# A change to a kernel

A Trainium2 kernel in raw Bass. Each change is traced through the code before it is run; then its result is given, and at the end why.

## The inputs

From the reference program:

~~~python
D_MODEL = 1024
BATCH = 1
SEQ = 512
DEPTH = 2
DEC_BATCH = 1
DEC_SEQ = 64
PAST_LEN = 256
CHUNK = 64
Q_BLOCK = 128
N_HEADS = 8
Q_LORA = 256
KV_LORA = 128
NOPE_DIM = 64
ROPE_DIM = 32
V_DIM = 64
QK_DIM = NOPE_DIM + ROPE_DIM
ATTN_W = N_HEADS * V_DIM
POOL_W = D_MODEL - ATTN_W
POOL_WINDOWS = (2, 4, 8, 16)
POOL_GROUPS = len(POOL_WINDOWS)
POOL_GC = POOL_W // POOL_GROUPS
POOL_HIST = max(POOL_WINDOWS) - 1
IN_W = Q_LORA + KV_LORA + ROPE_DIM + POOL_W
MIX_W = ATTN_W + POOL_W
D_FF = 128 * ((8 * D_MODEL // 3 + 127) // 128)
N_EXPERTS = 8
TOP_K = 2
D_EXPERT = D_FF // 2
N_DENSE = (DEPTH + 1) // 2
N_MOE = DEPTH // 2
ROPE_THETA = 10000.0
EPS = 1e-6
ATTN_SCALE = QK_DIM ** -0.5
NEG_INF = -1e30
kernel_name = 'hymba_mla_pool_stream_step'
~~~

The reference program's inputs, by name, type and shape:

~~~text
x_prompt: float32 [1, 512, 1024]
x_sample: float32 [1, 64, 1024]
c_prompt: float32 [1, 1024]
c_sample: float32 [1, 1024]
cache_ckv: float32 [2, 1, 256, 128]
cache_krope: float32 [2, 1, 256, 32]
state_pool: float32 [2, 1, 15, 512]
g_mix: float32 [2, 1024]
g_ffn: float32 [2, 1024]
w_ada: float32 [2, 1024, 6144]
b_ada: float32 [2, 6144]
w_in: float32 [2, 1024, 928]
g_q_lat: float32 [2, 256]
g_kv_lat: float32 [2, 128]
w_uq: float32 [2, 256, 768]
w_ukv: float32 [2, 128, 1024]
g_qn_nope: float32 [2, 64]
g_qn_rope: float32 [2, 32]
g_kn_nope: float32 [2, 64]
g_kn_rope: float32 [2, 32]
w_pool: float32 [2, 4, 128, 128]
pool_scale: float32 [2, 512]
w_out: float32 [2, 1024, 1024]
w_ffn_gate: float32 [1, 1024, 2816]
w_ffn_up: float32 [1, 1024, 2816]
w_ffn_down: float32 [1, 2816, 1024]
w_router: float32 [1, 1024, 8]
b_router: float32 [1, 8]
w_exp_gate: float32 [1, 8, 1024, 1408]
w_exp_up: float32 [1, 8, 1024, 1408]
w_exp_down: float32 [1, 8, 1408, 1024]
~~~

## The kernel

This version passes the check below. Parts that the changes do not touch are left out, as marked.

~~~python
from contextlib import ExitStack
import concourse.bass as bass
from concourse import mybir
ALU = mybir.AluOpType
ACT = mybir.ActivationFunctionType
F32 = mybir.dt.float32
U32 = mybir.dt.uint32
F32R = mybir.dt.float32r
AX = mybir.AxisListType
P = 128
D = 1024
KD = D // P
T_P, T_S = 512, 64
T = T_P + T_S
HALF = T // 2
DEPTH = 2
PAST = 256
CHUNK = 64
NH = 8
Q_LORA, KV_LORA = 256, 128
NOPE, ROPE, VD = 64, 32, 64
QK = NOPE + ROPE
# ... lines 23 to 30 left out
GRP_T = 3
# ... lines 32 to 43 left out
SCALE = QK ** -0.5
NEG = -1e30
TILES = [(t * P, min(P, T - t * P)) for t in range((T + P - 1) // P)]
KEYS = T_P + PAST + T_S
KTILES = [(t * P, min(P, KEYS - t * P)) for t in range((KEYS + P - 1) // P)]
NT, NKT = len(TILES), len(KTILES)
EXT = HIST + T_P + HIST + T_S
S_AT = HIST + T_P
SLOTS = 5
SLOT = 2 * KF * P
ADA_W = 256
ADA_PARTS = KD // 2
ADA_JOBS = 6 * DEPTH
EXP_N = KF + KD // 2
# ... lines 58 to 64 stand in the diff
def unit_rows(u):
    w, c, j = EXPERT_UNITS[u]
    return (4, W_GU[c]) if w != "d" else (4 if j < 2 else 3, W_DN)
UNIT_COLS = [unit_rows(u)[0] * unit_rows(u)[1] for u in range(UNITS_G)]
UNIT_AT = [sum(UNIT_COLS[:u]) for u in range(UNITS_G)]
PAIR_AT = {5: 0, 7: 1, 9: 2, 11: 3, 13: 4, 14: 5}
ROWS_AT = {15: 0, 16: 1, 17: 2}
def ada_slot(n):
    return n % SLOTS if n < 2 * ADA_PARTS else 1 + n % 2 if n < 20 else 1 + n % 3 if n < 30 else 1 + (n + 1) % 4
CHUNKS = [("ada", n, ada_slot(n)) for n in range(2 * ADA_PARTS)]
CHUNKS += [("u0", 0, 3), ("u1", 0, 4), ("q", 0, 0)]
CHUNKS += [("ada", n, ada_slot(n)) for n in range(2 * ADA_PARTS, ADA_JOBS * ADA_PARTS)]
CHUNKS += [("o0", 0, 0), ("o1", 0, 2), ("o2", 0, 3), ("o3", 0, 4)]
CHUNKS += [("dense", e * EXP_N + c, (1, 0, 2, 3, 4)[c % SLOTS]) for e in range(N_DENSE_PARTS) for c in range(EXP_N)]
CHUNKS += [("t0", 1, 1), ("t1", 1, 0), ("u0", 1, 2), ("u1", 1, 3), ("q", 1, 4), ("o0", 1, 1), ("o1", 1, 0), ("o2", 1, 2), ("o3", 1, 3)]
SLOT_OF = {(kind, n): s for kind, n, s in CHUNKS}
FILL_OF = {(kind, n): [x[2] for x in CHUNKS[:i + 1]].count(s) for i, (kind, n, s) in enumerate(CHUNKS)}
PREVIOUS = {(kind, n): next(((k, m) for k, m, r in reversed(CHUNKS[:i]) if r == s), None) for i, (kind, n, s) in enumerate(CHUNKS)}
# ... lines 83 to 86 left out
PLACES += [("a", u) for u in range(len(UNITS)) if u % 4 < 3]
# ... lines 88 to 91 left out
U_PARTS = [(0, KD)] + [(i, n) for i, halves in enumerate((2, 2, 1, 2, 1, 2, 1), 1) for n in [KD // halves] * halves]
U_AT = {j: (i, [p for p, _ in U_PARTS[:j]].count(i) * n, n) for j, (i, n) in enumerate(U_PARTS)}
U_COPIES = (1, 2, 1, 2, 1, 2, 1, 2)
DIFF_AT = {u: b for b, u in enumerate((8, 14, 20, 26))}
ADA_AT = {step: [e for e, at in zip(EVENTS, STEPS) if at == step] for step in STEPS}
def build(nc, d, o):
    with ExitStack() as ctx:
        def sb(name, shape, dt=F32):
            return ctx.enter_context(nc.sbuf_tensor(name, shape, dt))
        def sem(name):
            return ctx.enter_context(nc.semaphore(name))
        PS = ctx.enter_context(nc.psum_tensor("PS", [P, 8, 512], F32))
# ... lines 104 to 114 left out
        ident = sb("ident", [P, P])
# ... lines 116 to 142 left out
        before = sb("before", [P, P])
# ... lines 144 to 153 left out
        def msb(name, shape, dt=F32):
            return mixer_only.enter_context(nc.sbuf_tensor(name, shape, dt))
        work = msb("work", [P, NH * (T + KEYS) + NKT * 512])
        qT = work[0:QKM, 0:NH * T].rearrange("p (h t) -> p h t", h=NH)
        kT = work[0:QKM, NH * T:NH * (T + KEYS)].rearrange("p (h t) -> p h t", h=NH)
        V = work[:, NH * (T + KEYS):].rearrange("p (t n) -> p t n", t=NKT)
        wr = work[:, V_END:V_END + KD * 32].rearrange("p (k n) -> p k n", k=KD)
        found0 = work[:, V_END + KD * 32:V_END + KD * 32 + GRP_T * NT * P].rearrange("p (g t n) -> p g t n", g=GRP_T, t=NT)
        w_lat = work[:, NH * (T + KEYS):NH * (T + KEYS) + KD * LAT]
        qlT = msb("qlT", [P, 2, T])
        ckvT = msb("ckvT", [P, KEYS])
        uE = msb("uE", [P, POOL_G, EXT])
        win = msb("win", [P, 2, EXT])
        rstd = msb("rstd", [P, T])
        tok = msb("tok", [P, 2, NH * QK])
        sq = msb("sq", [P, 2, NH * QK])
        ropeA = msb("ropeA", [P, NH, ROPE])
        ropeB = msb("ropeB", [P, NH, ROPE])
        ropeX = msb("ropeX", [P, NH, ROPE])
# ... lines 173 to 182 stand in the diff
        bada = msb("bada", [P, DEPTH, 48])
        wpool = msb("wpool", [P, POOL_G * P])
        cT = msb("cT", [P, KD, 2])
        mixer_only.close()
        dense_only = ctx.enter_context(ExitStack())
        def dsb(name, shape):
            return dense_only.enter_context(nc.sbuf_tensor(name, shape, F32R))
        h_hi, h_lo = dsb("h_hi", [P, KD, T]), dsb("h_lo", [P, KD, T])
        dw_hi, dw_lo = dsb("dw_hi", [P, 2, D]), dsb("dw_lo", [P, 2, D])
        mid_hi, mid_lo = dsb("mid_hi", [P, KF, T]), dsb("mid_lo", [P, KF, T])
        dw3_hi, dw3_lo = [v[:, KF - 2:KF, :].rearrange("p k t -> p (k t)")[:, 0:D] for v in (mid_hi, mid_lo)]
        sg, mid = hT[:, 0:2, :], hT[:, 2:4, :]
        sqx_d, rstd_d = hT[:, 4:6, :], hT[:, 6, :]
# ... lines 196 to 211 left out
        const_in, x_in = sem("const_in"), sem("x_in")
        past_in = sem("past_in")
        out_sem = sem("stored")
        slot_full = [sem(f"slot_full{i}") for i in range(SLOTS)]
        expert_full = [sem(f"expert_full{i}") for i in range(MOE_SLOTS)]
        setup = sem("setup")
        gains_set = sem("gains_set")
        silu_c = sem("silu_c")
        ada_done, row_done, modT_done, mod_done, amod_done = sem("ada_done"), sem("row_done"), sem("modT_done"), sem("mod_done"), sem("amod_done")
        lat_in, mod_in = [sem("lat_in0"), sem("lat_in1")], sem("mod_in")
        c_in, c_cleared, wpool_in = sem("c_in"), sem("c_cleared"), sem("wpool_in")
        tab_done = sem("tab_done")
        squared, ssum_done, ms_done, rms_done, hn_done = sem("squared"), sem("ssum_done"), sem("ms_done"), sem("rms_done"), sem("hn_done")
        rinv_done, rb_done = sem("rinv_done"), sem("rb_done")
        h_prompt, h_sample = sem("h_prompt"), sem("h_sample")
        z_done, z_stat, zn_done, lat_T, lat_done = sem("z_done"), sem("z_stat"), sem("zn_done"), sem("lat_T"), sem("lat_done")
        kr_done = sem("kr_done")
        u_done, u_copied, win_done, d_done, pool_done, pool_copied = (
            sem("u_done"), sem("u_copied"), sem("win_done"), sem("d_done"), sem("pool_done"), sem("pool_copied"))
# ... lines 231 to 239 stand in the diff
            sem("silu_done"), sem("mid_done"), sem("acc_done"))
        h_split_hi, h_split_lo, dw_split_hi, dw_split_lo, mid_split_hi, mid_split_lo, dense_unit = (
            sem("h_split_hi"), sem("h_split_lo"), sem("dw_split_hi"), sem("dw_split_lo"), sem("mid_split_hi"), sem("mid_split_lo"),
            sem("dense_unit"))
        lg_done, top_done, tw_done, picked_done, rank_done, pos_done, tab_ready = (
            sem("lg_done"), sem("top_done"), sem("tw_done"), sem("picked_done"), sem("rank_done"), sem("pos_done"), sem("tab_ready"))
        rows_T, rows_copied, rows_stored, scattered, list_in = (
            sem("rows_T"), sem("rows_copied"), sem("rows_stored"), sem("scattered"), sem("list_in"))
        wr_in, lg_copied, found0_done, list0_done, tok0_done = (
            sem("wr_in"), sem("lg_copied"), sem("found0_done"), sem("list0_done"), sem("tok0_done"))
        zero_set, y_cleared, first_in = sem("zero_set"), sem("y_cleared"), [sem(f"first_in{t}") for t in range(GRP_T)]
        gathered, gtok_done, g_T, g_hi, g_lo = sem("gathered"), sem("gtok_done"), sem("g_T"), sem("g_hi"), sem("g_lo")
        hi_done, lo_done, unit_done = sem("hi_done"), sem("lo_done"), sem("unit_done")
        gsilu, gmid, m_T, m_hi, m_lo, y_copied, y_stored = (
            sem("gsilu"), sem("gmid"), sem("m_T"), sem("m_hi"), sem("m_lo"), sem("y_copied"), sem("y_stored"))
        back_in, weighed, back_T, added = [sem(f"back_in{t}") for t in range(NT)], sem("weighed"), sem("back_T"), sem("added")
        act_chain, dve_chain, pool_chain = sem("act_chain"), sem("dve_chain"), sem("pool_chain")
        PARTS = N_DENSE_PARTS
        row_dst = nc.dram_tensor("h_rows", (T, D), F32, kind="Internal").ap()
        y_dst = nc.dram_tensor("y_slots", ((N_LIST - 1) * GRP, D), F32, kind="Internal").ap()
# ... lines 260 to 269 left out
        U_BANK, Q_BANK, O_BANK, POOL_BANK = 6, (2, 0), (5, 6), (1, 2, 0, 7)
# ... lines 271 to 276 left out
            def step(self, ins):
                ins.then_inc(self.s, 1)
                self.n += 1
            def sync(self):
                self.eng.wait_ge(self.s, self.n)
        @block.sync
        def _(sp):
# ... lines 284 to 297 left out
            def fill(kind, n, src, width):
# ... lines 299 to 301 left out
                sp.dma_start(ring[:, s_, 0:width], src).then_inc(slot_full[s_], 16)
            def fill_ada(n):
                fill("ada", n, d["ada"][n // ADA_PARTS, n % ADA_PARTS], 2 * D)
            def fill_projections(l):
# ... lines 306 to 310 left out
                fill("q", l, d["w_q"][l], 2 * NH * QK + 2 * 512)
# ... lines 312 to 322 left out
            sp.dma_start(ident[:], d["ident"]).then_inc(c_in, 16)
            for n in range(SLOTS):
                fill_ada(n)
            for dst, src in ((bada, "b_ada"), (gmix, "g_norm")):
                sp.dma_start(dst[:], d[src]).then_inc(mod_in, 16)
# ... lines 328 to 332 left out
            for dst, src in ((cs, "cs"), (ptab, "ptab"), (glat, "g_lat"), (pscale, "pool_scale"), (iota8, "iota8"), (before, "before"),
                             (econst, "econst"), (tok_id, "tok_id"), (tok_u, "tok_u"), (fold, "fold"), (iota, "iota")):
                sp.dma_start(dst[:], d[src]).then_inc(const_in, 16)
# ... lines 336 to 345 left out
            sp.dma_start(work[QK:QKM, 0:NH * (T + KEYS)], d["chunk_mask"]).then_inc(mask_in, 16)
# ... lines 347 to 364 left out
            sp.dma_start(work[QK:QKM, 0:NH * (T + KEYS)], d["chunk_mask"]).then_inc(mask_in, 16)
# ... lines 366 to 372 left out
            sp.dma_start(y_dst.rearrange("(p g) (h n) -> p (g h) n", p=P, h=8),
                         zeros[:].unsqueeze(1).to_broadcast([P, 8 * (N_LIST - 1) * GRP_T, D // 8])).then_inc(y_cleared, 16)
            sp.wait_ge(y_done, KD + 1)
            sp.dma_start(wr, d["w_router"]).then_inc(wr_in, 16)
            def expert_unit(e, u, split):
# ... lines 378 to 380 left out
                if isinstance(e, int):
                    src = d["e_w"][e, a * P:(a + w) * P].rearrange("(p n) -> p n", p=P)
                else:
                    src = d["e_w"][bass.ds(e, 1), a * P:(a + w) * P].rearrange("a (p n) -> (a p) n", p=P)
                sp.dma_start(expert_ring[:, u % MOE_SLOTS, 0:w], src).then_inc(expert_full[u % MOE_SLOTS], 16)
            for u in range(MOE_SLOTS):
                if u == 4:
                    for t, (at, n) in enumerate(TILES):
# ... lines 389 to 411 left out
            for t, (at, n) in enumerate(TILES):
# ... lines 413 to 416 left out
        def _(pe):
# ... lines 418 to 420 left out
            def rms_sum(n):
# ... lines 422 to 429 left out
                for t in range(NORM_N):
                    at = t % 3 * NORM_T
                    mm = pe.matmul(PS[:, 6 + t // 3, at:at + NORM_T], rms[:, 1, t:t + 1].to_broadcast([NORM_T, P]), ident[0:NORM_T, 0:NORM_T],
                                   start=True, stop=True)
                mm.then_inc(rb_done, 1)
            def ada_turn(job):
                pe.wait_ge(row_done, job + 1)
                for b in range(2):
                    mm = pe.transpose(PS[:, 7, (2 + b) * P:(3 + b) * P], modrow[:, b * P:(b + 1) * P], ident[:])
# ... lines 439 to 458 left out
            def mixer(l):
                def latents(t):
                    at, n = TILES[t]
# ... lines 462 to 477 left out
                def latents_turn(t):
                    at, n = TILES[t]
# ... lines 480 to 482 left out
                    for b in range(3):
                        mm = pe.transpose(PS[:, 2 + t % 2, b * P:b * P + n], tok[0:n, t % 2, b * P:(b + 1) * P], ident[0:n, 0:n])
# ... lines 485 to 504 left out
                wq = ring[:, s, 0:2 * NH * QK].rearrange("p (k n) -> p k n", k=2)
                wk = ring[:, s, 2 * NH * QK:2 * NH * QK + 1024]
# ... lines 507 to 509 left out
                def project(j):
# ... lines 511 to 515 left out
                    if j < NT:
                        at, n = TILES[j]
# ... lines 518 to 526 left out
                def heads_turn(j):
                    at, n = TILES[j] if j < NT else KTILES[j - NT]
# ... lines 529 to 531 left out
                    for h in range(2):
# ... lines 533 to 535 left out
                        for q in range(4):
                            c = 4 * h + q
                            mm = pe.transpose(PS[0:QK, 4 + half_ % 2, q * P:q * P + n], tok[0:n, j % 2, c * QK:(c + 1) * QK], ident[0:n, 0:n])
# ... lines 539 to 550 left out
                def pool_groups(i):
                    b, h = i // 2, i % 2
                    pe.wait_ge(d_done, POOL_G * l + b + 1)
                    if i == 0:
                        pe.wait_ge(exp_done, U * (l + 1))
# ... lines 556 to 559 left out
                    pe.matmul(PS[:, POOL_BANK[i % 4], 0:HALF], wpool[:, b * P:(b + 1) * P], dT[:, b, h * HALF:(h + 1) * HALF],
                              start=True, stop=True).then_inc(pool_done, 1)
                U = len(UNITS)
                pe.wait_ge(mask_in, 16 * (l + 1))
                pe.wait_ge(v_copied, NKT * (l + 1))
                def scores(u):
                    i, h = UNITS[u]
                    at, n = TILES[i]
                    k0, nk = (0, at + P) if i < 4 else (T_P, PAST + T_S)
                    if u >= S_BUF:
                        pe.wait_ge(exp_done, U * l + u - S_BUF + 1)
                    pe.matmul(PS[0:n, u % S_BUF, 0:nk], qT[:, h, at:at + n], kT[:, h, k0:k0 + nk], start=True, stop=True).then_inc(s_done, 1)
                def key_blocks(i):
                    return [(b, b, P) for b in range(i + 1)] if i < 4 else [(b, 4 + b, KTILES[4 + b][1]) for b in range(3)]
# ... lines 574 to 616 stand in the diff
                    if m >= 3:
                        pe.wait_ge(x_done, KD * l + m - 2)
                    for h in range(2):
                        for q in range(KD):
                            k = (q + 4) % KD
                            if m == 0 and h == 0 and q == 4:
                                pe.wait_ge(o_copied, NT * (l + 1))
                            mm = pe.matmul(PS[:, 2 * (m % 3) + h, 0:HALF], ring[:, s, (m % 2) * D + k * P:(m % 2) * D + (k + 1) * P],
                                           hT[:, k, h * HALF:(h + 1) * HALF], start=(q == 0), stop=(q == KD - 1))
                    mm.then_inc(y_done, 1)
            def ffn(l):
                def products(g, bank, h, q, k, a_hi, a_lo, n):
                    W_hi, W_lo = [v[:, q * P:(q + 1) * P] for v in dense_buffers(g)]
                    hi, lo = a_hi[:, k, h * HALF:(h + 1) * HALF], a_lo[:, k, h * HALF:(h + 1) * HALF]
                    for t, (w_, x_) in enumerate(((W_hi, hi), (W_hi, lo), (W_lo, hi))):
# ... lines 632 to 641 left out
                for e in range(N_DENSE_PARTS):
                    for u in range(2 if e == 0 else 0, DENSE_UNITS):
# ... lines 644 to 662 left out
                        for h in range(2):
                            for q, k in enumerate(ks):
                                mm = products(g, bank, h, q, k, a_hi, a_lo, n)
                        mm.then_inc(dense_unit, 1)
            def turn_rows():
                def turn_row(t, k):
                    at, n = TILES[t]
                    b = ROW_BANK[t]
                    return pe.transpose(PS[0:n, b + k // 4, (k % 4) * P:(k % 4 + 1) * P], hT[:, k, at:at + n], ident[:])
# ... lines 672 to 698 left out
                for t, (at, n) in enumerate(TILES):
# ... lines 700 to 712 left out
            def turn_first(t):
# ... lines 714 to 716 left out
                for k in range(KD):
                    mm = pe.transpose(PS[:, FIRST_BANK[t] + k // 4, (k % 4) * P:(k % 4 + 1) * P], hg[:, t, k * P:(k + 1) * P], ident[:])
                mm.then_inc(g_T, 1)
            def turn_group(i, t):
                pe.wait_ge(gathered, i * 16 * GRP_T)
                pe.wait_ge(g_lo, i * GRP_T + t)
                for k in range(KD):
                    mm = pe.transpose(PS[:, 6 + k // 4, (k % 4) * P:(k % 4 + 1) * P], hg[:, t, k * P:(k + 1) * P], ident[:])
                mm.then_inc(g_T, 1)
            def group(i):
                n = pe.value_load(tab[0:1, bass.ds(i, 1)], min_val=1, max_val=GRP_T)
                def turn_pair(t, q):
                    for f in range(2 * q, min(2 * q + 2, KF)):
                        c, b = f // 4, f % 4
                        mm = pe.transpose(PS[:, 6 + f % 2, t * P:(t + 1) * P], mg[:, c % 2, t, b * P:(b + 1) * P], ident[:])
                    return mm
                for u, (w, c, j) in enumerate(EXPERT_UNITS):
# ... lines 734 to 757 left out
                    def body(t):
# ... lines 759 to 764 left out
                        for q in range(rows):
# ... lines 766 to 768 left out
                            for r, (x_, w_) in enumerate(((hi, W_hi), (hi, W_lo), (lo, W_hi))):
# ... lines 770 to 775 left out
            def experts():
# ... lines 777 to 789 left out
                for t, (at, n) in enumerate(TILES):
# ... lines 791 to 813 left out
        def _(act):
# ... lines 815 to 849 left out
            def norm(n):
# ... lines 851 to 854 left out
                act.activation(rms[:, 0, :], PS[0:NORM_T, 6, 0:NORM_N], ACT.Sqrt, bias=eps[0:NORM_T, :], scale=1.0 / D).then_inc(rms_done, 1)
                act.wait_ge(mod_done, 6 * l + 3 * which + 2)
                act.wait_ge(amod_done, n + 1)
                for k in range(KD):
                    act.wait_ge(hn_done, KD * n + k + 1)
                    act.activation(hT[:, k, 0:T_P], hT[:, k, 0:T_P], ACT.Identity, bias=mod[:, l, 24 * which + k, 0:1],
                                   scale=amod[:, l, which, k, 0:1]).then_inc(h_prompt, 1)
# ... lines 862 to 877 left out
            def mixer(l):
                for t, (at, n) in enumerate(TILES):
# ... lines 880 to 883 left out
                    for j, (c0, w) in enumerate(((0, Q_LORA), (Q_LORA, KV_LORA), (Q_LORA + KV_LORA, ROPE))):
                        chain.step(act.activation(sq[0:n, b, c0:c0 + w], PS[0:n, b, c0:c0 + w], ACT.Square,
                                                  scale=float(w) ** -0.5, accum_out=stat[0:n, b, j:j + 1]))
# ... lines 887 to 905 left out
                for j in range(QKT):
                    n = TILES[j][1] if j < NT else KTILES[j - NT][1]
# ... lines 908 to 914 left out
                    else:
                        act.activation(sq[0:n, j % 2, 0:512], PS[0:n, b0, :], ACT.Square).then_inc(qk_sq, 1)
                        act.copy(V[0:n, j - NT, :], PS[0:n, b0 + 1, :]).then_inc(v_copied, 1)
                    act.wait_ge(qk_sum, QKT * l + j + 1)
                    chain.step(act.activation(rst[0:n, j % 2, 0:8], stat[0:n, j % 2, 0:8], ACT.Sqrt, bias=eps[0:n, :], scale=1.0 / NOPE))
                    act.activation(rst[0:n, j % 2, 8:16], stat[0:n, j % 2, 8:16], ACT.Sqrt, bias=eps[0:n, :],
                                   scale=1.0 / ROPE).then_inc(qk_rms, 1)
                    ada_here(l, "q", j)
                    if j in U_AT and j and sum(U_AT[j][1:]) == KD:
                        pool_rows(U_AT[j][0])
                    if j >= 1:
                        heads_out(l, j - 1)
                    ada_here(l, "r", j)
                heads_out(l, QKT - 1)
                def pool_groups(i):
                    b, h = i // 2, i % 2
                    act.wait_ge(pool_done, 2 * POOL_G * l + i + 1)
                    act.activation(hT[:, 4 + b, h * HALF:(h + 1) * HALF], PS[:, POOL_BANK[i % 4], 0:HALF], ACT.Copy,
                                   scale=pscale[:, l, b:b + 1]).then_inc(pool_copied, 1)
# ... lines 934 to 941 stand in the diff
                    nk = at + P if i < 4 else PAST + T_S
                    act.wait_ge(max_done, U * l + u + 1)
# ... lines 944 to 955 stand in the diff
            def latents_out(l, t):
                at, n = TILES[t]
                kat = at if t < 4 else T_P + PAST
                act.wait_ge(lat_T, NT * l + t + 1)
                for b in range(2):
                    chain.step(act.activation(qlT[:, b, at:at + n], PS[:, 2 + t % 2, b * P:b * P + n], ACT.Copy, scale=glat[:, l, b:b + 1]))
                if l == 1 and t == 0:
                    act.wait_ge(out_sem, 16 * 6)
                act.activation(ckvT[:, kat:kat + n], PS[:, 2 + t % 2, 2 * P:2 * P + n], ACT.Copy, scale=glat[:, l, 2:3]).then_inc(lat_done, 1)
            def heads_out(l, j):
                at, n = TILES[j] if j < NT else KTILES[j - NT]
                dst = (qT if j < NT else kT)[0:QK, :, at:at + n]
                for h in range(2):
                    act.wait_ge(qk_T, 2 * (QKT * l + j) + h + 1)
                    src = PS[0:QK, 4 + (2 * j + h) % 2, :].rearrange("p (b t) -> p b t", b=4)[:, :, 0:n]
                    act.activation(dst[:, 4 * h:4 * h + 4, :], src, ACT.Copy,
                                   scale=g96[:, l, (0 if j < NT else 1):(1 if j < NT else 2)]).then_inc(qk_copied, 1)
# ... lines 973 to 1032 left out
            def experts():
                act.wait_ge(lg_done, 1)
                act.copy(rstd[:, 0:HALF], PS[:, 0, 0:HALF]).then_inc(lg_copied, 1)
                for t, (at, n) in enumerate(TILES):
# ... lines 1037 to 1069 left out
        def _(dve):
# ... lines 1071 to 1093 left out
            def norm(n):
                dve.wait_ge(rms_done, n + 1)
                dve.reciprocal(rms[:, 1, :], rms[:, 0, :]).then_inc(rinv_done, 1)
                dve.wait_ge(rb_done, n + 1)
                for k in range(KD):
                    dve.tensor_tensor(hT[:, k, :].rearrange("p (h t) -> p h t", h=2), x[:, k, :].rearrange("p (h t) -> p h t", h=2),
                                      PS[:, 6:8, 0:HALF], ALU.mult).then_inc(hn_done, 1)
# ... lines 1101 to 1105 left out
            def modulation(job):
                l, v = job // 6, job % 6
                dve.wait_ge(modT_done, job + 1)
                dve.tensor_tensor(mod[:, l, 8 * v:8 * v + 8, :].rearrange("p (j b) c -> p j b c", b=2),
                                  PS[:, 7, 2 * P:4 * P].rearrange("p (b j x) -> p j b x", b=2, j=4)[:, :, :, 0:2],
                                  bada[:, l, 8 * v:8 * v + 8].rearrange("p (j b) -> p j b", b=2).unsqueeze(3).to_broadcast([P, 4, 2, 2]),
                                  ALU.add).then_inc(mod_done, 1)
                if v % 3 == 1:
                    dve.wait_ge(mod_done, job + 1)
                    dve.scalar_tensor_tensor(out=amod[:, l, v // 3], in0=mod[:, l, 8 * v:8 * v + 8, :], scalar=1.0,
                                             in1=gmix[:, l, v // 3, :].unsqueeze(2).to_broadcast([P, KD, 2]),
                                             op0=ALU.add, op1=ALU.mult).then_inc(amod_done, 1)
# ... lines 1118 to 1122 left out
            def add_gated(bank, l, m, gate, last_sem):
                for h, c0, c1, a, cond in ((0, 0, HALF, 0, 0), (1, 0, T_P - HALF, HALF, 0), (1, T_P - HALF, HALF, T_P, 1)):
                    w = x[:, m, a:a + c1 - c0]
                    ins = dve.scalar_tensor_tensor(out=w, in0=PS[:, bank + h, c0:c1], scalar=mod[:, l, gate + m, cond:cond + 1],
                                                   in1=w, op0=ALU.mult, op1=ALU.add)
                ins.then_inc(last_sem, 1)
            def rotate(dst, src, tab, t, n, heads):
                cos = tab[0:n, 0, t, :].unsqueeze(1).to_broadcast([n, heads, ROPE])
                sin = tab[0:n, 1, t, :].unsqueeze(1).to_broadcast([n, heads, ROPE])
                hr = ROPE // 2
                A, B = ropeA[0:n, 0:heads, :], ropeB[0:n, 0:heads, :]
                chain.step(dve.tensor_tensor(A, src, cos, ALU.mult))
                chain.step(dve.tensor_tensor(B[:, :, 0:hr], src[:, :, hr:ROPE], sin[:, :, 0:hr], ALU.mult))
                chain.step(dve.tensor_tensor(B[:, :, hr:ROPE], src[:, :, 0:hr], sin[:, :, hr:ROPE], ALU.mult))
                chain.sync()
                return dve.tensor_tensor(dst, A, B, ALU.add)
            def mixer(l):
                for t, (at, n) in enumerate(TILES):
                    b = t % 2
                    dve.wait_ge(z_stat, NT * l + t + 1)
                    chain.step(dve.reciprocal(rst[0:n, b, 0:3], rst[0:n, b, 0:3]))
# ... lines 1144 to 1146 left out
                    chain.step(dve.tensor_scalar(tok[0:n, b, 0:Q_LORA], PS[0:n, b, 0:Q_LORA], rst[0:n, b, 0:1], None, ALU.mult))
                    dve.tensor_scalar(tok[0:n, b, Q_LORA:Q_LORA + KV_LORA], PS[0:n, b, Q_LORA:Q_LORA + KV_LORA], rst[0:n, b, 1:2],
                                      None, ALU.mult).then_inc(zn_done, 1)
                    chain.step(dve.tensor_scalar(ropeX[0:n, 0, :], PS[0:n, b, Q_LORA + KV_LORA:LAT], rst[0:n, b, 2:3], None, ALU.mult))
# ... lines 1151 to 1159 left out
                def pool_diff(b):
# ... lines 1161 to 1165 left out
                    chain.step(dve.scalar_tensor_tensor(out=dT[:, b, 0:T_P], in0=s[:, HIST:S_AT], scalar=1.0 / w, in1=uE[:, b, HIST:S_AT],
                                                        op0=ALU.mult, op1=ALU.subtract))
                    dve.scalar_tensor_tensor(out=dT[:, b, T_P:T], in0=s[:, S_AT + HIST:EXT], scalar=1.0 / w, in1=uE[:, b, S_AT + HIST:EXT],
                                             op0=ALU.mult, op1=ALU.subtract).then_inc(d_done, 1)
                for j in range(QKT):
                    n = TILES[j][1] if j < NT else KTILES[j - NT][1]
# ... lines 1172 to 1175 left out
                    if j < NT:
                        heads = sq[0:n, b, :].rearrange("p (h c) -> p h c", h=NH)
                        chain.step(dve.tensor_reduce(stat[0:n, b, 0:8], heads[:, :, 0:NOPE], AX.X, ALU.add))
                        dve.tensor_reduce(stat[0:n, b, 8:16], heads[:, :, NOPE:QK], AX.X, ALU.add).then_inc(qk_sum, 1)
                    else:
                        heads = sq[0:n, b, 0:512].rearrange("p (h c) -> p h c", h=NH)
# ... lines 1182 to 1184 left out
                    chain.step(dve.reciprocal(rst[0:n, b, :], rst[0:n, b, :]))
                    chain.sync()
                    rows = tok[0:n, b, :].rearrange("p (h c) -> p h c", h=NH)
                    if j < NT:
                        for g in range(2):
                            src = PS[0:n, b0 + g, 0:384].rearrange("p (h c) -> p h c", h=4)
                            r = rst[0:n, b, 4 * g:4 * g + 4].unsqueeze(2)
                            chain.step(dve.tensor_tensor(rows[:, 4 * g:4 * g + 4, 0:NOPE], src[:, :, 0:NOPE], r.to_broadcast([n, 4, NOPE]), ALU.mult))
                            r = rst[0:n, b, 8 + 4 * g:12 + 4 * g].unsqueeze(2)
                            chain.step(dve.tensor_tensor(ropeX[0:n, 4 * g:4 * g + 4, :], src[:, :, NOPE:QK], r.to_broadcast([n, 4, ROPE]), ALU.mult))
                        chain.sync()
                        rotate(rows[:, :, NOPE:QK], ropeX[0:n], qtab, j, n, NH).then_inc(qk_norm, 1)
                    else:
                        r = rst[0:n, b, 0:8].unsqueeze(2).to_broadcast([n, NH, NOPE])
                        dve.tensor_tensor(rows[:, :, 0:NOPE], PS[0:n, b0, :].rearrange("p (h c) -> p h c", h=NH), r,
                                          ALU.mult).then_inc(qk_norm, 1)
                    ada_here(l, "q", j)
                    ada_here(l, "r", j)
                U = len(UNITS)
                def largest(u):
                    i, h = UNITS[u]
                    at, n = TILES[i]
                    nk = at + P if i < 4 else PAST + T_S
                    dve.wait_ge(s_done, U * l + u + 1)
                    dve.tensor_reduce(nmax[0:n, u % S_BUF:u % S_BUF + 1], PS[0:n, u % S_BUF, 0:nk], AX.X, ALU.max,
                                      negate=True).then_inc(max_done, 1)
                def copy_probs(u):
                    i, h = UNITS[u]
                    n = TILES[i][1]
# ... lines 1214 to 1220 stand in the diff
                    else:
# ... lines 1222 to 1248 stand in the diff
                    if m:
                        sum_squares(2 * l + 1, m - 1)
                    if l == 0 and 4 <= m < 7:
                        split_dense(m - 4)
                    if l == 1 and m == KD - 1:
                        split_unit(0, 0)
                sum_squares(2 * l + 1, KD - 1)
            def route():
                dve.wait_ge(lg_done, 1)
                dve.tensor_copy(rstd[:, HALF:T], PS[:, 1, 0:HALF]).then_inc(lg_copied, 1)
                dve.wait_ge(lg_done, 2)
                v = PS[:, 0, 0:NT * N_EXP].rearrange("p (t e) -> p t e", t=NT)
                brb = br[:].unsqueeze(1).to_broadcast([P, 4, N_EXP])
# ... lines 1262 to 1273 left out
                each = lambda a: a.unsqueeze(1).to_broadcast([P, NT, N_EXP])
                for k in range(2):
                    chain.step(dve.tensor_tensor(oh[:, k], topf[:, :, k:k + 1].to_broadcast([P, NT, N_EXP]), each(iota8[:]), ALU.is_equal))
# ... lines 1277 to 1283 left out
                chain.step(dve.scalar_tensor_tensor(out=place0[:], in0=rank[:, 0:NT, 0], scalar=1.0, in1=picked[:, 0:NT, 0], op0=ALU.add, op1=ALU.mult))
# ... lines 1285 to 1288 left out
                for g in range(GRP_T):
                    dve.scalar_tensor_tensor(out=found0[:, g], in0=place0[:].unsqueeze(2).to_broadcast([P, NT, P]), scalar=-float(g * P),
                                             in1=iota[:].unsqueeze(1).to_broadcast([P, NT, P]), op0=ALU.add, op1=ALU.is_equal).then_inc(found0_done, 1)
# ... lines 1292 to 1305 left out
                chain.step(dve.tensor_scalar(over[:, 5, :], over[:, 5, :], float(GRP), None, ALU.mult))
# ... lines 1307 to 1309 left out
                chain.step(dve.tensor_tensor(pos_e[:, 0], pos_e[:, 0], each(over[:, 5, :]), ALU.mult))
# ... lines 1311 to 1313 left out
                for k in range(2):
                    chain.step(dve.tensor_tensor(oh[:, k], oh[:, k], pos_e[:, 0], ALU.mult))
# ... lines 1316 to 1322 left out
                for j in range(MAX_OVER):
                    chain.sync()
                    chain.step(dve.scalar_tensor_tensor(out=pos_e[:, 1, 0, :], in0=over[:, 4, :], scalar=float(j), in1=big, op0=ALU.is_equal, op1=ALU.mult))
                    chain.sync()
                    chain.step(dve.tensor_tensor(pos_e[:, 1, 1, :], pos_e[:, 1, 0, :], econst[:, 0, :], ALU.mult))
                    chain.step(dve.scalar_tensor_tensor(out=pos_e[:, 1, 2, :], in0=over[:, 3, :], scalar=1.0, in1=pos_e[:, 1, 0, :], op0=ALU.add, op1=ALU.mult))
# ... lines 1329 to 1338 left out
                chain.step(dve.reciprocal(tw[:, :, 3:4], tw[:, :, 2:3]))
                chain.sync()
                chain.step(dve.tensor_tensor(tw[:, :, 2:3], tw[:, :, 1:2], tw[:, :, 3:4], ALU.mult))
# ... lines 1342 to 1351 left out
            def group(i):
# ... lines 1353 to 1362 left out
                for u in range(UNITS_G):
                    if u in (4, 8, 12):
                        c = u // 4 - 1
                        part = mg[:, c % 2, :, 0:W_GU[c]]
                        wide(lambda q: dve.tensor_tensor(part[:, 0:q], part[:, 0:q], PS[:, 3:3 + q, 0:W_GU[c]], ALU.mult),
# ... lines 1368 to 1375 left out
            def experts():
# ... lines 1377 to 1391 left out
                for t, (at, n) in enumerate(TILES):
                    for j in range(2):
                        dve.tensor_scalar(weigh[0:n, t, j, 0:n], ident[0:n, 0:n], tw[0:n, t, 3 - j:4 - j], None, ALU.mult).then_inc(weighed, 1)
                for t in range(NT):
                    add_back(t)
            def add_back(t):
                at, n = TILES[t]
                dve.wait_ge(back_T, t + 1)
                cond = 0 if t < 4 else 1
                for k in range(KD):
                    w = x[:, k, at:at + n]
                    ins = dve.scalar_tensor_tensor(out=w, in0=PS[:, 2 * (t % 4) + k // 4, (k % 4) * P:(k % 4) * P + n],
                                                   scalar=mod[:, DEPTH - 1, 40 + k, cond:cond + 1], in1=w, op0=ALU.mult, op1=ALU.add)
                ins.then_inc(added, 1)
            def ffn(l):
# ... lines 1407 to 1411 left out
                for e in range(N_DENSE_PARTS):
                    for u in range(DENSE_UNITS):
# ... lines 1414 to 1416 left out
                        if turned:
# ... lines 1418 to 1420 left out
                            dve.tensor_tensor(mid[:, c % 2, :].rearrange("p (h t) -> p h t", h=2), sg[:, c % 2, :].rearrange("p (h t) -> p h t", h=2),
                                              PS[:, b0 + 2:b0 + 4, 0:HALF], ALU.mult).then_inc(mid_done, 1)
# ... lines 1423 to 1446 left out
            for l in range(DEPTH):
                norm(2 * l)
                if l == 0:
# ... lines 1450 to 1452 left out
                    dve.tensor_scalar(g96[:, :, 0], g96[:, :, 0], SCALE, None, ALU.mult).then_inc(gains_set, 1)
# ... lines 1454 to 1457 left out
        def _(pool):
            chain = Chain(pool, pool_chain)
            def tables(l):
# ... lines 1461 to 1463 left out
                for j, tab in enumerate((qtab, ktab)):
                    for half, lo, hi in ((0, 0, ROPE), (1, 0, hr), (1, hr, ROPE)):
                        ga, gb = (lo, hi) if half == 0 else (hr - lo, hr - lo + hr)
                        pool.tensor_tensor(tab[:, half, :, lo:hi], cs[:, half, :, lo:hi],
                                           grow[:, l, j, ga:gb].unsqueeze(1).to_broadcast([P, NT, hi - lo]), ALU.mult).then_inc(tab_done, 1)
            def norm(n):
# ... lines 1470 to 1472 left out
                for k in range(KD):
                    pool.wait_ge(hn_done, KD * n + k + 1)
                    pool.tensor_scalar(hT[:, k, T_P:T], hT[:, k, T_P:T], amod[:, l, which, k, 1:2], mod[:, l, 24 * which + k, 1:2],
                                       ALU.mult, ALU.add).then_inc(h_sample, 1)
            def windows(l):
                pool.wait_ge(setup, l + 1)
                pool.wait_ge(past_in, 64 * (l + 1))
                for b in range(POOL_G):
                    pool.wait_ge(u_copied, 3 * (POOL_G * l + b + 1))
                    if b >= 1 or l:
                        pool.wait_ge(d_done, POOL_G * l + b)
                    src = uE[:, b, :]
                    for i in range(b + 1):
                        dst = win[:, (b + b - i) % 2, :]
                        step = 1 << i
                        lo = 2 * step - 1
                        chain.step(pool.tensor_tensor(dst[:, lo:EXT], src[:, lo:EXT], src[:, lo - step:EXT - step], ALU.add))
                        chain.sync()
                        src = dst
                    pool.tensor_tensor(src[:, HIST:HIST + 16], src[:, HIST:HIST + 16], ptab[:, b, :], ALU.mult).then_inc(win_done, 1)
            def rope_keys(l):
                for j in range(NKT):
                    n = KTILES[j][1]
                    jj = j + NT
                    pool.wait_ge(qk_T, 2 * (QKT * l + jj - 1))
                    rows = tok[0:n, jj % 2, :].rearrange("p (h c) -> p h c", h=NH)
                    pool.tensor_copy(rows[:, :, NOPE:QK], kr[0:n, j:j + 1, :].to_broadcast([n, NH, ROPE])).then_inc(krc_done, 1)
            pool.memset(zeros[:], 0.0).then_inc(zero_set, 1)
            pool.memset(slot_tok[:], 0).then_inc(zero_set, 1)
            pool.wait_ge(zero_set, 2)
            pool.dma_start(list_dst.rearrange("(p g) o -> p (g o)", p=P), slot_tok[:]).then_inc(y_stored, 16)
            for l in range(DEPTH):
                norm(2 * l)
                if l == 0:
                    pool.wait_ge(const_in, 16 * CONSTS)
                tables(l)
                rope_keys(l)
                windows(l)
                norm(2 * l + 1)
            pool.wait_ge(rows_T, NT)
            pool.wait_ge(rows_stored, 16 * NT)
            for t in range(GRP_T):
                pool.wait_ge(tok0_done, t + 1)
                pool.indirect_dma_start(hg[:, t, :], None, row_dst, bass.IndirectOffsetOnAxis(group_tok[:, t:t + 1], 0)).then_inc(first_in[t], 16)
            pool.wait_ge(y_cleared, 16)
            pool.wait_ge(y_stored, 16)
            pool.wait_ge(pos_done, 1)
            for k in range(2):
                for t, (at, n) in enumerate(TILES):
                    pool.indirect_dma_start(list_dst, bass.IndirectOffsetOnAxis(pos[0:n, k, t:t + 1], 0), tok_u[0:n, t:t + 1],
                                            None).then_inc(scattered, 16)
            def gather(i):
                pool.tensor_copy(group_tok[:], slot_tok[:, bass.ds(i * GRP_T, GRP_T)]).then_inc(gtok_done, 1)
                pool.wait_ge(gtok_done, i)
# ... lines 1527 to 1532 left out
            with pool.Fori(0, pool.value_load(tab[0:1, 13:14], min_val=N_EXP, max_val=N_EXP + MAX_OVER)) as i:
                pool.wait_ge(g_T, (i + 1) * GRP_T)
                n = gather(i + 1)
                dst = y_dst.rearrange("(g t p) n -> g p t n", t=GRP_T, p=P)[bass.ds(i, 1)].rearrange("a p t n -> (a p) t n")
                with pool.If(n > 1):
                    pool.wait_ge(y_copied, i * 2 + 4)
                    pool.dma_start(dst, yg).then_inc(y_stored, 16)
                with pool.Else():
                    pool.wait_ge(y_copied, i * 2 + 4)
                    pool.dma_start(dst[:, 0:1, :], yg[:, 0:1, :]).then_inc(y_stored, 16)
# ... lines 1543 to 1545 left out
            for t, (at, n) in enumerate(TILES):
# ... lines 1547 to 1551 left out
def constants():
# ... lines 1553 to 1565 left out
    before = (p[:, None] < p[None, :]).astype(np.float32)
# ... lines 1567 to 1570 left out
    at = 2 * np.arange(MASKS)[:, None]
# ... lines 1572 to 1574 left out
    mask = np.concatenate([np.tile(mask_q, NH), np.tile(mask_k, NH)], 1).astype(np.float32)
    return {"chunk_mask": mask, "before": before, "econst": econst, "tok_id": tok_id, "tok_u": tok_id.astype(np.uint32), "fold": (p[:, None] % 32 == e[None, :]).astype(np.float32), "iota": np.tile(p[None, :] + 1.0, (P, 1)).astype(np.float32), "ident": np.eye(P, dtype=np.float32), "cs": np.ascontiguousarray(cs), "ptab": ptab, "iota8": iota8}
def kernel(**inp):
# ... lines 1578 to 1586 left out
    w_ukv = a["w_ukv"].reshape(DEPTH, KV_LORA, NH, NOPE + VD)
    w_ukv = np.concatenate([w_ukv[..., :NOPE].reshape(DEPTH, KV_LORA, -1), w_ukv[..., NOPE:].reshape(DEPTH, KV_LORA, -1)], -1)
    w_uq = a["w_uq"].reshape(DEPTH, 2, P, NH * QK).transpose(0, 2, 1, 3).reshape(DEPTH, P, -1)
# ... lines 1590 to 1650 left out
~~~

## The check

Each version is built for the chip and then run in the instruction-level simulator with its race detector on. The run must end, and the outputs must be finite and agree with the reference within bounds. A version can fail by a data race, a semaphore race, a deadlock, NaN or inf, wrong values, a read of memory that it has not written, or a refusal by the build. The simulator fills memory that was never written with NaN and refuses most reads of bytes that still belong to an earlier tile.

## Change 1, to the kernel above

~~~diff
--- before.py
+++ after.py
@@ -58,7 +58,7 @@
 UNITS = [(i, h) for i in range(NT) for h in range(NH)]
 MASKS = T_P // P
 QKM = QK + MASKS
-S_BUF, P_BUF = 3, 2
+S_BUF, P_BUF, T_BUF = 3, 3, 2
 EXPERT_UNITS = [(w, c, j) for c in range(3) for w in "gu" for j in range(2)]
 EXPERT_UNITS += [("d", 0, 0), ("d", 0, 1), ("d", 1, 0), ("d", 1, 1), ("d", 0, 2), ("d", 1, 2)]
 UNITS_G = len(EXPERT_UNITS)
@@ -173,10 +173,11 @@
         kr = msb("kr", [P, NKT, ROPE])
         nmax = msb("nmax", [P, S_BUF])
         psumr = msb("psumr", [P, 2, NH])
-        rinv = msb("rinv", [P, NH])
+        rsum = msb("rsum", [P, 2, NH])
         prob = sq[:].rearrange("p b n -> p (b n)").rearrange("p (b n) -> p b n", b=S_BUF)
         tok3 = tok[:].rearrange("p b n -> p (b n)").rearrange("p (b n) -> p b n", b=3)
-        probT, otok = tok3[:, 0:P_BUF, :], tok3[:, P_BUF, :]
+        probT = tok3
+        diag = msb("diag", [P, S_BUF, P])
         sqx = sq[:, :, 0:T]
         modrow = msb("modrow", [P, ADA_W])
         scT = msb("scT", [P, KD, 32])
@@ -231,9 +232,8 @@
         qk_done, qk_sq, qk_sum, qk_rms, qk_norm, krc_done, qk_T, qk_copied = (
             sem("qk_done"), sem("qk_sq"), sem("qk_sum"), sem("qk_rms"), sem("qk_norm"), sem("krc_done"), sem("qk_T"), sem("qk_copied"))
         v_copied = sem("v_copied")
-        s_done, max_done, exp_done, pT_done, pT_copied, pv_done, o_scaled, o_T, o_copied = (
-            sem("s_done"), sem("max_done"), sem("exp_done"), sem("pT_done"), sem("pT_copied"), sem("pv_done"), sem("o_scaled"),
-            sem("o_T"), sem("o_copied"))
+        s_done, max_done, exp_done, rsum_done, diag_done, pT_done, pT_copied, pv_done, o_copied = (
+            sem("s_done"), sem("max_done"), sem("exp_done"), sem("rsum_done"), sem("diag_done"), sem("pT_done"), sem("pT_copied"), sem("pv_done"), sem("o_copied"))
         mask_in = sem("mask_in")
         y_done, x_done = sem("y_done"), sem("x_done")
         silu_done, mid_done, acc_done = (
@@ -574,43 +574,37 @@
                 def probs_turn(u):
                     i, h = UNITS[u]
                     n = TILES[i][1]
-                    pe.wait_ge(exp_done, U * l + u + 1)
-                    if u >= P_BUF:
-                        pe.wait_ge(pT_copied, U * l + u - P_BUF + 1)
+                    pe.wait_ge(diag_done, U * l + u + 1)
+                    if u >= T_BUF:
+                        pe.wait_ge(pT_copied, U * l + u - T_BUF + 1)
                     for b, kb, nk in key_blocks(i):
-                        mm = pe.transpose(PS[0:nk, S_BUF + u % P_BUF, b * P:b * P + n], prob[0:n, u % S_BUF, b * P:b * P + nk], ident[0:n, 0:n])
+                        mm = pe.matmul(PS[0:nk, S_BUF + u % T_BUF, b * P:b * P + n], prob[0:n, u % S_BUF, b * P:b * P + nk],
+                                       diag[0:n, u % S_BUF, 0:n], start=True, stop=True)
                     mm.then_inc(pT_done, 1)
                 def values(u):
                     i, h = UNITS[u]
-                    n = TILES[i][1]
-                    pe.wait_ge(pT_copied, U * l + u + 1)
+                    at, n = TILES[i]
+                    pe.wait_ge(pT_copied, U * l + u + 2)
                     if h == 0 and i >= 2:
                         pe.wait_ge(o_copied, NT * l + i - 1)
                     kb_ = key_blocks(i)
                     for m, (b, kb, nk) in enumerate(kb_):
-                        mm = pe.matmul(PS[0:n, O_BANK[i % 2], h * VD:(h + 1) * VD], probT[0:nk, u % P_BUF, b * P:b * P + n],
-                                       V[0:nk, kb, h * VD:(h + 1) * VD], start=(m == 0), stop=(m == len(kb_) - 1))
-                    mm.then_inc(pv_done, 1)
-                def outputs_turn(i):
-                    n = TILES[i][1]
-                    pe.wait_ge(o_scaled, NT * l + i + 1)
-                    for b in range(4):
-                        mm = pe.transpose(PS[:, O_BANK[i % 2], b * P:b * P + n], otok[0:n, b * P:(b + 1) * P], ident[0:n, 0:n])
-                    mm.then_inc(o_T, 1)
-                for u in range(U + 3):
+                        for j in range(2):
+                            mm = pe.matmul(PS[j * VD:(j + 1) * VD, O_BANK[i % 2], h // 2 * P:h // 2 * P + n], V[0:nk, kb, (h + j) * VD:(h + j + 1) * VD],
+                                           probT[0:nk, (u + j) % P_BUF, b * P:b * P + n], start=(m == 0), stop=(m == len(kb_) - 1))
+                            if m == len(kb_) - 1:
+                                mm.then_inc(pv_done, 1)
+                for u in range(U + 4):
                     if u < U:
                         scores(u)
                     if 2 <= u < U + 2:
                         probs_turn(u - 2)
-                    if u >= 3:
-                        values(u - 3)
-                    if u >= NH + 4 and (u - 4) % NH == 0:
-                        outputs_turn((u - 4) // NH - 1)
+                    if u >= 4 and u % 2 == 0:
+                        values(u - 4)
                     ada_here(l, "a", u)
                     if u >= U:
                         for i in range(4 * (u - U), min(4 * (u - U) + 4, 2 * POOL_G)):
                             pool_groups(i)
-                outputs_turn(NT - 1)
                 pe.wait_ge(pool_copied, 2 * POOL_G * (l + 1))
                 for m in range(KD):
                     s = have(f"o{m // 2}", l)
@@ -934,8 +928,15 @@
                 U = len(UNITS)
                 def outputs(i):
                     at, n = TILES[i]
-                    act.wait_ge(o_T, NT * l + i + 1)
+                    act.wait_ge(pv_done, U * l + NH * (i + 1))
                     act.copy(hT[:, 0:4, at:at + n], PS[:, O_BANK[i % 2], :].rearrange("p (b t) -> p b t", b=4)[:, :, 0:n]).then_inc(o_copied, 1)
+                def diagonal(u):
+                    i, h = UNITS[u]
+                    n = TILES[i][1]
+                    act.wait_ge(rsum_done, U * l + u + 1)
+                    if u >= S_BUF:
+                        act.wait_ge(pT_done, U * l + u - S_BUF + 1)
+                    act.activation(diag[0:n, u % S_BUF, 0:n], ident[0:n, 0:n], ACT.Copy, scale=rsum[0:n, i % 2, h:h + 1]).then_inc(diag_done, 1)
                 for u in range(U):
                     i, h = UNITS[u]
                     at, n = TILES[i]
@@ -944,12 +945,15 @@
                     if u >= S_BUF:
                         act.wait_ge(pT_done, U * l + u - S_BUF + 1)
                     if h == 0 and i >= 2:
-                        act.wait_ge(o_scaled, NT * l + i - 1)
+                        act.wait_ge(rsum_done, U * l + NH * (i - 1))
                     act.activation(prob[0:n, u % S_BUF, 0:nk], PS[0:n, u % S_BUF, 0:nk], ACT.Exp, bias=nmax[0:n, u % S_BUF:u % S_BUF + 1],
                                    accum_out=psumr[0:n, i % 2, h:h + 1]).then_inc(exp_done, 1)
+                    if u:
+                        diagonal(u - 1)
                     if u >= NH + 5 and (u - 5) % NH == 0:
                         outputs((u - 5) // NH - 1)
                     ada_here(l, "a", u)
+                diagonal(U - 1)
                 for i in range(2 * POOL_G):
                     pool_groups(i)
                 outputs(NT - 1)
@@ -1214,7 +1218,7 @@
                     dve.wait_ge(pT_done, U * l + u + 1)
                     if u >= P_BUF:
                         dve.wait_ge(pv_done, U * l + u - P_BUF + 1)
-                    src, dst = PS[:, S_BUF + u % P_BUF, :], probT[:, u % P_BUF, :]
+                    src, dst = PS[:, S_BUF + u % T_BUF, :], probT[:, u % P_BUF, :]
                     if i < 4:
                         w = (i + 1) * P
                         dve.tensor_copy(dst[:, 0:w], src[:, 0:w]).then_inc(pT_copied, 1)
@@ -1222,27 +1226,23 @@
                         v = lambda b, n_, lo, hi: b[0:n_, lo * P:hi * P].rearrange("p (b t) -> p b t", t=P)[:, :, 0:n]
                         chain.step(dve.tensor_copy(v(dst, P, 0, 2), v(src, P, 0, 2)))
                         dve.tensor_copy(v(dst, T_S, 2, 3), v(src, T_S, 2, 3)).then_inc(pT_copied, 1)
-                def outputs_scale(i):
+                def reciprocal(u):
+                    i, h = UNITS[u]
                     n = TILES[i][1]
-                    dve.wait_ge(exp_done, U * l + NH * (i + 1))
-                    chain.step(dve.reciprocal(rinv[0:n, :], psumr[0:n, i % 2, :]))
-                    chain.sync()
-                    dve.wait_ge(pv_done, U * l + NH * (i + 1))
-                    if i >= 1:
-                        dve.wait_ge(o_T, NT * l + i)
-                    dve.tensor_tensor(otok[0:n, :].rearrange("p (h v) -> p h v", h=NH), PS[0:n, O_BANK[i % 2], :].rearrange("p (h v) -> p h v", h=NH),
-                                      rinv[0:n, :].unsqueeze(2).to_broadcast([n, NH, VD]), ALU.mult).then_inc(o_scaled, 1)
+                    dve.wait_ge(exp_done, U * l + u + 1)
+                    if h == 0 and i >= 2:
+                        dve.wait_ge(diag_done, U * l + NH * (i - 1))
+                    dve.reciprocal(rsum[0:n, i % 2, h:h + 1], psumr[0:n, i % 2, h:h + 1]).then_inc(rsum_done, 1)
                 for u in range(U + 3):
                     if u < U:
                         largest(u)
+                    if 1 <= u < U + 1:
+                        reciprocal(u - 1)
                     if 2 <= u < U + 2:
                         copy_probs(u - 2)
-                    if u >= NH + 3 and (u - 3) % NH == 0:
-                        outputs_scale((u - 3) // NH - 1)
                     if u in DIFF_AT:
                         pool_diff(DIFF_AT[u])
                     ada_here(l, "a", u)
-                outputs_scale(NT - 1)
                 for m in range(KD):
                     dve.wait_ge(y_done, KD * l + m + 1)
                     add_gated(2 * (m % 3), l, m, 16, x_done)
~~~

### Trace

1. The hunks in order.
 - Constants: P_BUF goes from 2 to 3 (probT slots in SBUF); T_BUF = 2 (PSUM banks 3 and 4 for turned probabilities).
 - Buffers: rinv (32 B) is replaced by rsum [P,2,8] (64 B) and diag [P,3,128] (1536 B). probT takes all three 512-column thirds of tok; otok goes.
 - Semaphores: o_scaled and o_T leave, rsum_done and diag_done arrive, so the number is unchanged.
 - PE: probs_turn becomes a matmul against diag. values handles two heads and writes the output already turned into O_BANK. outputs_turn goes, and the loop runs to U+4.
 - ACT: outputs waits on pv_done, diagonal(u) is new, and exp waits on rsum_done at the first head.
 - DVE: the copy source bank uses T_BUF, and reciprocal(u) replaces outputs_scale.

2. Algebra of probs_turn. The stationary operand is `prob[0:n, ..., b*P:b*P+nk]` and the moving one is `diag[0:n, ..., 0:n]`. The result is [nk, n], with element (k,q) = prob[q,k]·diag[q,q], which is the transpose already scaled by the query row's reciprocal. For the sample tile, n = 64 and the blocks are 128, 128, 64 (KEYS = 832, so KTILES[6] is 64 wide). exp writes nk = 320 columns and the blocks read 0:320. For tile 1, exp writes 256 columns and blocks 0 and 1 read 256. diag is an ident copy times a [n,1] scale over 0:n by 0:n, so every byte read is written. Off-diagonal zeros meet finite exponentials and make no NaN.

3. Algebra of values. Stationary is V[0:nk, 64 columns] and moving is probT[0:nk, n columns], giving [64, n] at partitions j*64. The head pair (h, h+1) goes to column block h//2. Feature h*64+v needs row (h%2)*64+v of block h//2, exactly where j puts it. outputs copies [128, 4, n] into hT[:, 0:4], as the final projection expects. U = 40 and NH = 8, so a pair never crosses a tile.

4. Could the interleaved start flags destroy a partial sum? For m=0, j=0 clears the bits of quadrants 0 and 1, and j=1 those of 2 and 3. The Trainium skill (PSUM page) puts the cleared region at the bank times the written quadrants, so the two open groups are independent. Heads 2 and 3 later use start in the same bank and quadrants, but heads 0 and 1 are finished, and only bits are cleared. Their data stays. An output starting at partition 64 with 64 columns is a legal column tile, and the moving width of at most 128 fits a bank.

5. pv_done. Each values call increments it twice, once per j at the last block. After values(0) it is 2, and after values(38) it is 40 (plus U*l). For copy_probs(3), `pv_done >= U*l + u - P_BUF + 1` = 1, met by the last j=0 matmul of unit 0; slot 0 is read by that j alone. copy_probs(4) needs 2, the j=1 finish, for slot 1. The skill's tensor page says matmuls start and complete in program order, so the count names the right unit.

6. pT_copied. values(0) waits for 2, meaning units 0 and 1 are copied; values(38) waits for 40. Slots for values(16) are 16%3=1 and 17%3=2. DVE may meanwhile fill unit 18's slot 0, last used by unit 15, and that copy waits for pv_done 16. The PSUM source alternates 3 and 4: probs_turn(2) waits for pT_copied 1 before rewriting bank 3. No bank has a simultaneous reader.

7. SBUF reuse of prob and diag. exp(3) and diagonal(3) both wait for pT_done 1, the PE read of slot 0. diagonal(u) waits for rsum_done u+1, and probs_turn(u) for diag_done u+1. Since diagonal(u) follows exp(u) through reciprocal(u), which waited on exp_done u+1, prob is complete as well.

8. psumr and rsum have two tile slots. At u=16, exp waits for rsum_done 8, so tile 0's sums have been read. reciprocal(16) waits for diag_done 8, so tile 0's reciprocals have been read. At u=32 both waits are 24. In layer 1 the first two tiles have no explicit wait, yet ACT's exp follows max_done from DVE and DVE's reciprocal follows exp_done from ACT, both beyond all layer-0 uses.

9. Does the new cycle among engines stall? At iteration u, PE does scores(u), probs_turn(u-2), values(u-4). ACT does exp(u), diagonal(u-1). DVE does largest(u), reciprocal(u-1), copy_probs(u-2).
 - Middle trip, u=20: probs_turn(18) needs diagonal(18), ACT trip 19, which needs reciprocal(18), DVE trip 19, which needs exp(18).
 - values(16) needs copy_probs(17), DVE trip 19, needing probs_turn(17), PE trip 19, and pv_done 15, from values(14) at PE trip 18.
 - It also needs o_copied 1 from outputs(0) at ACT trip 13, which waits for pv_done 8, from values(6) at PE trip 10.
 Every dependency points to an earlier trip or to an earlier place in the same trip.

10. The tail. PE trip 40 does probs_turn(38), values(36) and pool groups 0 to 3. Trip 41 does probs_turn(39), then groups 4 to 7. Trip 42 does values(38), and trip 43 nothing. Can a pool-group wait hold back what ACT needs? ACT passes diagonal(39) once reciprocal(39), DVE trip 40, is done, and pT_done 37 came at PE trip 38. It then serves pool copies before outputs(4). copy_probs(39) needs pv_done 37, from values(36), which PE issued before the groups. outputs(4) waits for pv_done 40 from trip 42. Lines 556 to 559, with some of the group waits, are left out.

11. Output banks 5 and 6. values(24) waits for o_copied 2 before reusing bank 6. Bank 5's earlier reader, heads_out, precedes the first exp on ACT, and the values chain passes through ACT. The final projection waits for o_copied NT*(l+1) inside m=0, before m=2 writes bank 5. Banks 3 and 4 were last read by DVE copies that values(38) awaited.

12. tok's third slot was otok and is now probT slot 2. Its former contents were read by heads_turn on PE; copy_probs(2) follows PE's pT_done. Layer 1's new tok writes follow the layer-0 projection, hence all values reads.

13. ident on ACT is a new read. The c_in wait on ACT is in omitted lines, but PE must have used ident for transposes that ACT awaited through lat_T, so the load is ordered before it. SBUF-to-SBUF Copy with a [n,1] scale is legal on ScalarE.

14. Placement: net growth is 1568 B in the mixer stack, moving modrow, scT, bada, wpool and cT up. Dense buffers start at the same base and can now overlie diag. diag's last PE read in layer 0 precedes y_done, and layer 1 writes diag only after its own scores, after the dense matmuls on PE. The other sizes are left out, so no total can be formed; the room stays an open risk.

15. The removed chain.sync in outputs_scale guarded only rinv, which is gone. The sample copies still run in DVE order before the pT_copied increment.

16. Forecast: the changed pipeline should run through and give the reference's values. The riskiest new access is the paired values matmul at partitions 64 to 127 with interleaved start flags; per-quadrant clearing and `pT_copied, U * l + u + 2` close it. What remains is SBUF space and hidden lines that might name a removed buffer.

Verdict before the run: it passes the check (chance of passing: 85 in 100).

### Result

The version passed the check. It also gave the right result on a Trainium2 chip.

## Why change 1 passed

A near version deadlocked:

~~~text
DeadlockException: Deadlock detected!
simulate(): machine quiescent with 21 timeline(s) still parked — deadlock:
  core 0 I-12721: parked on SemWait { wait: SyncWait { sync_type: semaphore, id: 161, ant_name: Some("max_done"), wait_mode: sem_ge_imm, wait_value: Some(4), wait_reg: None }, receive_overhead_ns: 4 }
  core 0 I-1533: parked on SemWait { wait: SyncWait { sync_type: semaphore, id: 164, ant_name: Some("diag_done"), wait_mode: sem_ge_imm, wait_value: Some(1), wait_reg: None }, receive_overhead_ns: 29 }
[cut]
~~~

From that version to this one (the hunks that bear on the fault; one other is left out):

~~~diff
--- before.py
+++ after.py
@@ -931,4 +931,11 @@
                     act.wait_ge(pv_done, U * l + NH * (i + 1))
                     act.copy(hT[:, 0:4, at:at + n], PS[:, O_BANK[i % 2], :].rearrange("p (b t) -> p b t", b=4)[:, :, 0:n]).then_inc(o_copied, 1)
+                def diagonal(u):
+                    i, h = UNITS[u]
+                    n = TILES[i][1]
+                    act.wait_ge(rsum_done, U * l + u + 1)
+                    if u >= S_BUF:
+                        act.wait_ge(pT_done, U * l + u - S_BUF + 1)
+                    act.activation(diag[0:n, u % S_BUF, 0:n], ident[0:n, 0:n], ACT.Copy, scale=rsum[0:n, i % 2, h:h + 1]).then_inc(diag_done, 1)
                 for u in range(U):
                     i, h = UNITS[u]
@@ -942,7 +949,10 @@
                     act.activation(prob[0:n, u % S_BUF, 0:nk], PS[0:n, u % S_BUF, 0:nk], ACT.Exp, bias=nmax[0:n, u % S_BUF:u % S_BUF + 1],
                                    accum_out=psumr[0:n, i % 2, h:h + 1]).then_inc(exp_done, 1)
+                    if u:
+                        diagonal(u - 1)
                     if u >= NH + 5 and (u - 5) % NH == 0:
                         outputs((u - 5) // NH - 1)
                     ada_here(l, "a", u)
+                diagonal(U - 1)
                 for i in range(2 * POOL_G):
                     pool_groups(i)
@@ -1209,5 +1219,5 @@
                     if u >= P_BUF:
                         dve.wait_ge(pv_done, U * l + u - P_BUF + 1)
-                    src, dst = PS[:, S_BUF + u % P_BUF, :], probT[:, u % P_BUF, :]
+                    src, dst = PS[:, S_BUF + u % T_BUF, :], probT[:, u % P_BUF, :]
                     if i < 4:
                         w = (i + 1) * P
@@ -1481,12 +1491,4 @@
                         src = dst
                     pool.tensor_tensor(src[:, HIST:HIST + 16], src[:, HIST:HIST + 16], ptab[:, b, :], ALU.mult).then_inc(win_done, 1)
-            def reciprocals(l):
-                U = len(UNITS)
-                for u, (i, h) in enumerate(UNITS):
-                    n = TILES[i][1]
-                    pool.wait_ge(rsum_done, U * l + u + 1)
-                    if u >= S_BUF:
-                        pool.wait_ge(pT_done, U * l + u - S_BUF + 1)
-                    pool.tensor_scalar(diag[0:n, u % S_BUF, 0:n], ident[0:n, 0:n], rsum[0:n, i % 2, h:h + 1], None, ALU.mult).then_inc(diag_done, 1)
             def rope_keys(l):
                 for j in range(NKT):
@@ -1507,5 +1509,4 @@
                 rope_keys(l)
                 windows(l)
-                reciprocals(l)
                 norm(2 * l + 1)
             pool.wait_ge(rows_T, NT)
~~~

The easiest place to break was the new link between `exp_done` and the probability turn: some engine must build `diag` before PE can turn unit 0. Here ACT does it. Trip 1 runs `diagonal(0)` after DVE's `reciprocal(0)`, also in trip 1, so nothing that `diagonal(0)` needs lies behind DVE's wait for `pT_done` in trip 2 (`copy_probs(0)`), and `diag_done` can reach 1 even while DVE stands there.

In the near version Pool built `diag` in `reciprocals(l)`, after `windows(l)`. For `b >= 1`, `windows` waits for `d_done`, first raised by `pool_diff(0)` at DVE trip 8 (`DIFF_AT`). DVE cannot pass trip 2: `copy_probs(0)` needs `pT_done` 1, PE needs `diag_done` 1, and Pool is still in `windows`. The message shows the two ends: I-1533 parked on `diag_done` 1, likely PE's `probs_turn(0)`, and I-12721 parked on `max_done` 4, likely ACT's exp of unit 3, whose `largest(3)` is DVE trip 3. The Pool wait is not in the lines shown, so that link comes from the code.

The near version also copied from `S_BUF + u % P_BUF`: unit 2 would read bank 5 while PE wrote bank 3. That was not run. The passing line uses `T_BUF`. The rule, from the code: an in-order engine may not hold a producer behind a wait that can be met only after its consumer has that producer's result.

The trace in hindsight. The forecast was right. Step 9 decided it: it placed `diagonal(u-1)` in ACT trip u and `reciprocal(u-1)` in DVE trip u, and found each dependency met earlier; step 10 did the same for the tail. Step 6 checked the banks 3 and 4 that the near version mixed up. Step 10 left part of the pool-group waits to unprinted lines, step 13 inferred the order of the `ident` load from PE's earlier transposes because ACT's own wait is unprinted, and step 14 could not form the space total. The result settles all three, along with the doubt about a left-out use of a removed buffer, and the chip run gave the right values.

To carry over. When a new stage is put between a producer and its consumer on another engine, check what already stands ahead of it in that engine's program, and that no earlier wait there needs the consumer to advance first.
